# A change to a kernel

A Trainium2 kernel in Tile. Each change is traced through the code before it is run; then its result is given, and at the end why.

## The inputs

From the reference program:

~~~python
D_MODEL = 2048
BATCH = 1
SEQ = 256
DEPTH = 2
CTX_LEN = 256
GRID_W = 64
D_MIX = D_MODEL
HEAD_DIM = 128
ATTN_W = D_MIX // 2
N_HEADS = ATTN_W // HEAD_DIM
N_KV_HEADS = 2
GQA_GROUP = N_HEADS // N_KV_HEADS
KV_W = N_KV_HEADS * HEAD_DIM
POOL_W = D_MIX // 4
POOL_WINDOWS = (2, 4, 8, 16)
POOL_GROUPS = len(POOL_WINDOWS)
POOL_GC = POOL_W // POOL_GROUPS
FOURIER_W = D_MIX - ATTN_W - POOL_W
FOURIER_GROUPS = 4
FOURIER_GC = FOURIER_W // FOURIER_GROUPS
OFF_Q = 0
OFF_K = OFF_Q + ATTN_W
OFF_V = OFF_K + KV_W
OFF_POOL = OFF_V + KV_W
OFF_FOURIER = OFF_POOL + POOL_W
OFF_GATE = OFF_FOURIER + FOURIER_W
IN_W = OFF_GATE + D_MIX
Q_BLOCK = 128
ROPE_THETA = 10000.0
AXIS_ROT = HEAD_DIM // 2
EPS = 1e-6
kernel_name = "hybrid_gqa_pool_fourier_prefix_dit"
_drawn_inputs = setup_inputs
def setup_inputs(seed: int = 0) -> dict:
    key = jax.random.key(seed)
    ks = jax.random.split(key, 20)
    f32 = jnp.float32
    nrm = lambda k, shape: jax.random.normal(k, shape, f32)
    return {
        "x": nrm(ks[0], (BATCH, SEQ, D_MODEL)),
        "c": nrm(ks[1], (BATCH, D_MODEL)),
        "ctx": nrm(ks[2], (BATCH, CTX_LEN, D_MODEL)),
        "c_ctx": nrm(ks[3], (D_MODEL,)),
        "ada_w": nrm(ks[4], (DEPTH, D_MODEL, 3 * D_MODEL)) * (0.5 * D_MODEL ** -0.5),
        "ada_b": nrm(ks[5], (DEPTH, 3 * D_MODEL)) * 0.01,
        "norm_g": 1.0 + 0.02 * nrm(ks[6], (DEPTH, D_MODEL)),
        "w_in": nrm(ks[7], (DEPTH, D_MODEL, IN_W)) * (D_MODEL ** -0.5),
        "q_norm_g": 1.0 + 0.02 * nrm(ks[8], (DEPTH, HEAD_DIM)),
        "k_norm_g": 1.0 + 0.02 * nrm(ks[9], (DEPTH, HEAD_DIM)),
        "pool_w": nrm(ks[10], (DEPTH, POOL_GROUPS, POOL_GC, POOL_GC)) * (POOL_GC ** -0.5),
        "pool_scale": 1.0 + 0.02 * nrm(ks[11], (DEPTH, POOL_W)),
        "fourier_w": nrm(ks[12], (DEPTH, FOURIER_GROUPS, FOURIER_GC, FOURIER_GC)) * (FOURIER_GC ** -0.5),
        "w_out": nrm(ks[13], (DEPTH, D_MIX, D_MODEL)) * (D_MIX ** -0.5),
        "final_norm_g": 1.0 + 0.02 * nrm(ks[14], (D_MODEL,)),
    }
def setup_inputs(seed=0):
    import zlib
    import numpy as np
    out = dict(_drawn_inputs(seed))
    spreads = {}
    factors = {'ctx': 5.366,
     'ada_b': 8.0,
     'norm_g': 8.0,
     'q_norm_g': 8.0,
     'k_norm_g': 8.0,
     'pool_scale': 8.0,
     'final_norm_g': 2.787}
    for name, (base, spread) in spreads.items():
        noise = np.random.default_rng([zlib.crc32(name.encode()), seed]).standard_normal(out[name].shape)
        drawn = base * np.exp(spread * noise) if base else spread * noise
        out[name] = __import__('jax').numpy.asarray(drawn.astype(out[name].dtype))
    for name, factor in factors.items():
        out[name] = (out[name] * factor).astype(out[name].dtype)
    return out
~~~

## The kernel

This version passes the check below. Parts that the changes do not touch are left out, as marked.

~~~python
import math
from contextlib import ExitStack
import numpy as np
import concourse.bacc as bacc
import concourse.bass as bass
import concourse.tile as tile
from concourse import mybir
from concourse._compat import with_exitstack
from concourse.bass_utils import run_bass_kernel_spmd
F32 = mybir.dt.float32
F32R = mybir.dt.float32r
I32 = mybir.dt.int32
BF16 = mybir.dt.bfloat16
AF = mybir.ActivationFunctionType
ALU = mybir.AluOpType
AX = mybir.AxisListType
P = 128
D = 2048
KT = D // P
N = 256
C = 256
T = N + C
NH = 8
EPS = 1e-6
WINDOWS = (2, 4, 8, 16)
AHEAD = 400
ST = 4
KS = 8
ND = (0, 0, 0, 0, 0, 1, 1, 1, 1, 1)
KG = 4
NE = 3
DLOW = -60
LAG_K = 13.0
PFK, QK, Q0 = 2, 1, 1
RATE = 14
LOOK = 42
LATE = 40
WIDE = 3
TJ = 2
T2 = 11
LEAD = 3
LAG_S, LAG_T, LAG_E, LAG_Q = 4.3, 1.4, 5.6, 0.0
GROUPS = (1, 1, 2, 2, 2, 2, 2, 2, 1, 1)
LOW = -400
CHAIN = 200
PRE = 6
FILL = ((1.69, 1.5, 0.55, 1.43, 1.0), (0.04, 1.61, 0.01, 0.66, 0))
VB, VG, VF, VS, VC, VW = 0, 96, 128, 144, 152, 184
@with_exitstack
def backbone(
    ctx: ExitStack,
    tc: tile.TileContext,
    xT: bass.AP,
    vec: bass.AP,
    ada0: bass.AP,
    adar: bass.AP,
    wb: bass.AP,
    wg: bass.AP,
    wo: bass.AP,
    wot: bass.AP,
    fgr: bass.AP,
    wgs: bass.AP,
    gqk: bass.AP,
    pw: bass.AP,
    fw: bass.AP,
    rope: bass.AP,
    band: bass.AP,
    icnt: bass.AP,
    dft0: bass.AP,
    cc: bass.AP,
    ident: bass.AP,
    out: bass.AP,
):
    nc = tc.nc
    V, S, G, PE = nc.vector, nc.scalar, nc.gpsimd, nc.tensor
    const = ctx.enter_context(tc.tile_pool(name="const", bufs=1))
    hp = ctx.enter_context(tc.tile_pool(name="hp", bufs=1))
    ap_ = ctx.enter_context(tc.tile_pool(name="ap", bufs=1))
    wp = ctx.enter_context(tc.tile_pool(name="wp", bufs=3))
    t2p = ctx.enter_context(tc.tile_pool(name="t2p", bufs=T2))
    sp = ctx.enter_context(tc.tile_pool(name="sp", bufs=4))
    mm = ctx.enter_context(tc.tile_pool(name="mm", bufs=4, space=bass.MemoryType.PSUM))
    sm = ctx.enter_context(tc.tile_pool(name="sm", bufs=4, space=bass.MemoryType.PSUM))
    late = {"f4": ctx.enter_context(tc.tile_pool(name="f4p", bufs=4))}
    count = [0]
    def name(s):
        count[0] += 1
        return f"{s}_{count[0]}"
    def t2(s, shape=(P, 512), dt=F32):
        return t2p.tile(list(shape), dt, tag="t2", name=name(s))
    def mmt():
        return mm.tile([P, 512], F32, tag="mm", name=name("mm"))
    def smt():
        return sm.tile([P, 512], F32, tag="sm", name=name("sm"))
    vt = const.tile([P, VW], F32, name="vt")
    nc.sync.dma_start(vt, vec)
    abq = const.tile([P, 2, 2, KT, 2], F32, name="abq")
    xk = [ap_.tile([P, 4, T], F32, tag=f"A{g}", name=f"x0_{g}") for g in range(4)]
    def load_x(g, n):
        for j in range(0, 4, n):
            nc.sync.dma_start(xk[g][:, j : j + n], xT[:, 4 * g + j : 4 * g + j + n])
    idt = const.tile([P, P], F32, name="idt")
    ones = const.tile([P, P], F32, name="ones")
    V.memset(ones, 1.0)
    epst = const.tile([P, 1], F32, name="epst")
    V.memset(epst, EPS)
    acc = const.tile([P, 64, 2, 2], F32, name="acc")
    V.memset(acc, 0.0)
    ab = [const.tile([P, 2, KT, 2], F32, name=f"ab{l}") for l in range(2)]
    gate = [const.tile([P, KT, 2], F32, name=f"gate{l}") for l in range(2)]
# ... lines 111 to 114 left out
    def silu(dst, src, tmp):
        S.activation(tmp, src, AF.Tanh, scale=0.5)
        V.tensor_scalar(tmp, tmp, 1.0, 0.5, op0=ALU.add, op1=ALU.mult)
        V.tensor_mul(dst, tmp, src)
    def split(src, hi, lo):
        i = S.copy(hi, src)
        V.tensor_sub(lo, src, hi.bitcast(F32))
        return i
    def wpiece(ap, shape):
        with tc.high_priority(offset=ahead[0]):
            raw = wp.tile(list(shape), F32, tag="raw", name=name("raw"))
            nc.sync.dma_start(raw, ap)
            hi = wp.tile(list(shape), F32R, tag="whi", name=name("whi"))
            lo = wp.tile(list(shape), F32R, tag="wlo", name=name("wlo"))
            pace[0] = split(raw, hi, lo)
        return hi, lo
    pace = [None]
    ahead = [0]
    def store_cb(cvk, tp):
        PE.transpose(tp, cvk, idt)
        crow = t2("crow", (32, P))
        S.copy(crow, tp)
        dp = ctx.enter_context(tc.tile_pool(name="dp", bufs=1, space=bass.MemoryType.DRAM))
        cd = dp.tile([32, P], F32, name="cd")
        late["store"] = lambda: nc.sync.dma_start(cd, crow)
        late["cd"] = cd.rearrange("(v k) p -> v (k p)", v=2)
        late["gd"] = dp.tile([KT, P], F32, name="gd")
    def ada_units():
# ... lines 143 to 150 left out
        for seg in segs:
            h = seg[0][1]
            with tc.high_priority(offset=LOW):
                cbt = rp.tile([P, 2, 1024], F32, tag="cbt", bufs=1, name=name("cbt"))
                for v in range(2 if seg[0][0] < 48 else 1):
                    nc.sync.dma_start(cbt[:, v], late["cd"][v, 1024 * h : 1024 * h + 1024].partition_broadcast(P))
            for u, _ in seg:
                with tc.high_priority(offset=LOW):
                    raw = rp.tile([P, 1024], F32, tag="araw", bufs=3, name=name("araw"))
                    d = nc.sync.dma_start(raw, adar[u, h])
                    tc.add_manual_dep(
                        d.ins, pace[0].ins.name, mybir.DependencyInfo(mybir.DependencyClass.Sync, mybir.DependencyReason.DATA)
                    )
                    for v in range(2 if u < 48 else 1):
                        junk = rp.tile([P, 1024], BF16, tag="ajunk", bufs=1, name=name("ajunk"))
# ... lines 166 to 172 left out
    def fill(n=1):
        owed[0] += n
        while owed[0] >= 1 and done[0] < 128:
            owed[0] -= 1
            if next(ada, None) is not None:
                done[0] += 1
    def fill_to(n):
        while done[0] < n:
            fill()
        owed[0] = 0.0
    def ada_cols(dst, u0, b0):
        n = KT
        V.tensor_reduce(dst, acc[:, u0 : u0 + n].rearrange("p u h v -> p u v h"), axis=AX.X, op=ALU.add)
        V.tensor_add(dst, dst, adab[:, b0 : b0 + n].unsqueeze(2).to_broadcast([P, n, 2]))
    def scale_cols(dst, l):
        V.tensor_scalar(dst, dst, 1.0, None, op0=ALU.add)
        V.tensor_mul(dst, dst, ng[:, l * KT : (l + 1) * KT].unsqueeze(2).to_broadcast([P, KT, 2]))
    def rstd_row(ss, r):
        S.activation(r, ss, AF.Sqrt, bias=epst, scale=1.0 / D)
        V.reciprocal(r, r)
        return r
    def rsqrt_small(ss, n, final):
        v = sp.tile([P, n], F32, tag="nv", name=name("nv"))
        V.tensor_scalar(v, ss, 1.0 / P, EPS, op0=ALU.mult, op1=ALU.add)
        y = sp.tile([P, n], F32, tag="ny", name=name("ny"))
        t = sp.tile([P, n], F32, tag="nt", name=name("nt"))
        yi, vi = y.bitcast(I32), v.bitcast(I32)
        V.tensor_scalar(yi, vi, 1, None, op0=ALU.logical_shift_right)
        V.tensor_scalar(yi, yi, -1, 0x5F3759DF, op0=ALU.mult, op1=ALU.add)
        for i in range(3):
            f = final if i == 2 else 1.0
            V.scalar_tensor_tensor(t, y, -0.5 * f, y, op0=ALU.mult, op1=ALU.mult)
            V.tensor_mul(t, t, v)
            V.scalar_tensor_tensor(y, t, 1.5 * f, y, op0=ALU.add, op1=ALU.mult)
        return y
    class H:
        def __init__(self, nt, tag, rot=0):
            self.both = [hp.tile([P, 2, nt], F32R, tag=f"h{(k + rot) % KT}", name=name(tag)) for k in range(KT)]
            self.hi = [t[:, 0] for t in self.both]
            self.lo = [t[:, 1] for t in self.both]
    def make_h(h, k, x, rstd, l, vs=(0, 1)):
        xn = x if vs == (1,) else t2("xn", (P, T))
        al = slice(vs[0] * N, vs[-1] * N + N)
        V.tensor_mul(xn[:, al], x[:, al], rstd[:, al])
        for v in vs:
            c = slice(v * N, v * N + N)
            a1, a0 = ab[l][:, 1, k, v : v + 1], ab[l][:, 0, k, v : v + 1]
            if l == 1:
                S.activation(xn[:, c], xn[:, c], AF.Identity, bias=a0, scale=a1)
            else:
                V.tensor_scalar(xn[:, c], xn[:, c], a1, a0, op0=ALU.mult, op1=ALU.add)
        split(xn[:, al], h.hi[k][:, al], h.lo[k][:, al])
    class Side:
        def __init__(self):
            self.q, self.t = [], 0.0
        def add(self, key, gen, delay, after=None):
            self.q.append([key, gen, self.t + delay, after])
        def step(self, e):
            try:
                cost, lag = next(e[1])
                self.t += cost
                e[2] = self.t + lag
            except StopIteration:
                self.q.remove(e)
        def tick(self, dt):
            self.t += dt
            for e in self.q[:WIDE]:
                if e[2] <= self.t and not any(o[0] == e[3] for o in self.q):
                    self.step(e)
                    return
        def finish(self, key):
            while any(e[0] == key for e in self.q):
                self.step(self.q[0])
    side = Side()
    def b_piece(h, accs, kk, hi, lo, ks=0):
        for tt, a in enumerate(accs):
            c = slice(tt * P, tt * P + P)
            for j in range(2):
                k = 2 * kk + j
                mm3(a, h.hi[k][:, c], h.lo[k][:, c], hi[:, j], lo[:, j], k == ks, k == KT - 1)
                side.tick(0.64)
    def b_chunk(l, ch, h, ntt, nfill, ks=0):
        accs = [mmt() for _ in range(ntt)]
        for kk in range(ks // 2, 8):
            hi, lo = wpiece(wb[l, ch, kk], (P, 2, 512))
            b_piece(h, accs, kk, hi, lo, ks)
            fill(nfill)
        return accs
    def a_tile(w, h, order, nt, nfill, ks=0):
        a = mmt()
        for half in range(ks // 8, 2):
            j0 = max(0, ks - 8 * half)
            hi, lo = wpiece(w[half, :, j0:], (P, 8 - j0, P))
            for j in range(j0, 8):
                k = order[half * 8 + j]
                s0, s1 = half * 8 + j == ks, half * 8 + j == 15
                if nt == N:
                    PE.matmul(a.rearrange("p (s n) -> p s n", s=2), hi[:, j - j0], h.both[k][:, :, :N], start=s0, stop=False)
                    PE.matmul(a[:, :N], lo[:, j - j0], h.hi[k][:, :N], start=False, stop=s1)
                else:
                    mm3(a[:, :nt], hi[:, j - j0], lo[:, j - j0], h.hi[k][:, :nt], h.lo[k][:, :nt], s0, s1)
                if nt == T or j % 2:
                    side.tick(0.64)
            fill(nfill)
        return a
    def evac_tok(accs, ntt, ncol=512):
        hi, lo = pair8(ntt, (512,))
        with tc.high_priority(offset=AHEAD):
            for tt in range(ntt):
                split(accs[tt], hi[:, tt], lo[:, tt])
        return hi, lo
    def pair8(n, rest):
        q8 = late["q8"]
        if n == 4:
            return [q8.tile([P, n, *rest], F32R, tag="q8", name=name("q8")) for _ in range(2)]
        t = q8.tile([P, 2, n, *rest], F32R, tag="q8", name=name("q8"))
        return t[:, 0], t[:, 1]
    def mm3(o, ah, al, bh, bl, start=True, stop=True):
        PE.matmul(o, ah, bh, start=start, stop=False)
        PE.matmul(o, ah, bl, start=False, stop=False)
        PE.matmul(o, al, bh, start=False, stop=stop)
    def pool_branch(l, u, mixed, off, nst):
        nt = nst * N
        pwt, it, br = tabs["p"]
        prev = None
        def second(g, zs):
            y = smt()
            PE.matmul(y[:, :nt], pwt[:, g], zs, start=True, stop=True)
            for s in range(nst):
                V.scalar_tensor_tensor(
                    mixed[2][:, g, off + s * N : off + s * N + N], y[:, s * N : s * N + N], psc[:, l * 4 + g : l * 4 + g + 1], it[:, g],
                    op0=ALU.mult, op1=ALU.mult,
                )
        for g in range(4):
            z = smt()
            for s in range(nst):
                for mt in range(2):
                    for i in range(2):
                        PE.matmul(
                            z[:, s * N : s * N + N], u[i][:, 2 * s + mt, g * P : g * P + P], br[g][:, mt],
                            start=mt == 0 and i == 0, stop=mt == 1 and i == 1,
                        )
            zs = t2("z", (P, nt))
# ... lines 316 to 322 left out
    def f4(s, shape, dt=F32R):
        return late["f4"].tile(list(shape), dt, tag="f4", name=name(s))
    def fourier_loads(l):
        fwt = t2("fw", (P, 512))
        nc.sync.dma_start(fwt, fw[l])
        cct = t2("cct", (P, 2, P))
        nc.sync.dma_start(cct, cc)
        tabs.update(fw=(fwt, cct))
# ... lines 331 to 344 left out
    def fourier_tables(l):
# ... lines 346 to 348 left out
        dr = wp.tile([P, 2, N], F32, tag="raw", name=name("dft"))
# ... lines 350 to 355 left out
        for i in range(2):
            f = smt()
            PE.matmul(f, cct[:, i], fwt, start=True, stop=True)
            fs = 1.0 / math.sqrt(N * P)
            S.activation(fh[:, i], f, AF.Copy, scale=fs)
# ... lines 361 to 395 left out
    def rope_tables(l):
# ... lines 397 to 400 left out
        gc = const.tile([P, 2, P], F32, tag="gc", name=name("gc"))
        V.tensor_copy(gc, gt[:, 0:4:2])
        tb_ = []
        for w in range(2):
            tb = const.tile([P, 2, 2, P], F32, tag=f"tab{w}", name=name("tab"))
# ... lines 406 to 410 left out
    def head_rstd(raws, nh, final):
        ss = sp.tile([P, len(raws), nh], F32, tag="ss", name=name("ss"))
        for i, (tt, r) in enumerate(raws):
            sq = t2("sq", (P, nh, P))
            S.activation(sq, r.rearrange("p (h d) -> p h d", d=P), AF.Square)
            V.tensor_reduce(ss[:, i], sq, axis=AX.X, op=ALU.add)
        return rsqrt_small(ss.rearrange("p a b -> p (a b)"), len(raws) * nh, final)
    def rope_one(tt, r, nh, w):
# ... lines 419 to 434 left out
    def evac_raw(accs):
        res = []
        with tc.high_priority(offset=AHEAD):
            for tt, a in enumerate(accs):
                r = t2("raw")
                S.copy(r, a)
                res.append((tt, r))
        return res
    def k_prep(kraw, kT):
# ... lines 444 to 449 left out
        for (tt, r), ko in zip(kraw, kos):
            tp = smt()
            for hh in range(2):
                PE.transpose(tp[:, hh * P : hh * P + P], ko[:, hh], idt)
            c = slice(tt * P, tt * P + P)
            split(tp[:, : 2 * P].rearrange("p (h n) -> p h n", h=2), kT[0][:, :, c], kT[1][:, :, c])
            yield 0.21, 0.8
    def q_prep(qraw, qT, rq):
        rq.append(head_rstd(qraw, 4, P ** -0.5))
        for tt, r in qraw:
            qo = rope_one(tt, r, 4, 0)
            yield 0.0, 3.0 if tt == 0 else 1.0
            tp = smt()
            for hh in range(4):
                PE.transpose(tp[:, hh * P : hh * P + P], qo[:, hh], idt)
            c = slice(tt * P, tt * P + P)
            split(tp.rearrange("p (h n) -> p h n", h=4), qT[0][:, :, c], qT[1][:, :, c])
            yield 0.43, 0.0
    def attention(g, qt, qT, rq, kT, vv, mixed, off):
        rq = rq[0]
        kts = range(4) if qt < 2 else range(2, 4)
        k0, nk = kts[0] * P, len(kts) * P
        c = slice(qt * P, qt * P + P)
        ck = slice(k0, k0 + nk)
        cg = slice(g * P, g * P + P)
        ps = []
        nm = sp.tile([P, 3, 4], F32, tag="nm", name=name("nm"))
        for h in range(4):
            s = smt()
            mm3(s[:, :nk], qT[0][:, h, c], qT[1][:, h, c], kT[0][:, g, ck], kT[1][:, g, ck])
            V.tensor_reduce(nm[:, 0, h : h + 1], s[:, :nk], axis=AX.X, op=ALU.max, negate=True)
            V.tensor_mul(nm[:, 1, h : h + 1], nm[:, 0, h : h + 1], rq[:, 4 * qt + h : 4 * qt + h + 1])
            p = t2("p")
            S.activation(
                p[:, :nk], s[:, :nk], AF.Exp, bias=nm[:, 1, h : h + 1], scale=rq[:, 4 * qt + h : 4 * qt + h + 1],
                accum_out=nm[:, 2, h : h + 1],
            )
            V.reciprocal(nm[:, 2, h : h + 1], nm[:, 2, h : h + 1])
            S.activation(p[:, :nk], p[:, :nk], AF.Copy, scale=nm[:, 2, h : h + 1])
            ps.append(p)
            yield 0.64 * nk / T, LAG_S if h == 3 else LAG_Q
        o = smt()
        prev = None
        def pv(i, kt, ph, pl):
            mm3(o, vv[0][:, kt, cg], vv[1][:, kt, cg], ph, pl, i == 0, i == len(kts) - 1)
        for i, kt in enumerate(kts):
            tp = smt()
            for h in range(4):
                PE.transpose(tp[:, h * P : h * P + P], ps[h][:, i * P : i * P + P], idt)
            ph, pl = t2("pth", (P, 512), F32R), t2("ptl", (P, 512), F32R)
            split(tp, ph, pl)
            if prev:
                yield 0.43, 0.0
                pv(*prev)
                yield 0.64, LAG_T
            else:
                yield 0.43, LAG_T + 0.5
            prev = (i, kt, ph, pl)
        pv(*prev)
        S.copy(mixed[g][:, :, off + qt * P : off + qt * P + P], o.rearrange("p (h n) -> p h n", h=4))
        yield 0.64, 0.0
    def layer(l, h, xs, chunk0):
# ... lines 512 to 520 left out
        for g in (2, 3) if l == 0 else ():
            mixed[g] = ap_.tile([P, 4, T], F32, tag=f"A{g}", name=name("mix"))
        ahead[0] = AHEAD
        u = evac_tok(accs, ntt)
        eg = {m: gate_evac(a, nt) for m, a in early.items()}
        side.add("pool", pool_branch(l, u, mixed, off, nst), LAG_E)
        side.add("ft", fourier_tables(l), 0.0)
        if l == 1:
            side.finish("ss")
            mc = make_ctx()
            next(mc)
        def gated(m, th):
            mx = mixed[m // 4][:, m % 4, off : off + nt]
            V.scalar_tensor_tensor(mx, mx, 0.5, th, op0=ALU.mult, op1=ALU.mult)
        accs = b_chunk(l, 1, h, ntt, FILL[l][0], KS if l == 0 else 0)
        side.finish("pool")
        side.finish("ft")
        for m, th in eg.items():
            gated(m, th)
        if l == 0:
            with tc.high_priority(offset=AHEAD):
                for tt in range(ntt):
                    V.tensor_add(part[:, tt], part[:, tt], accs[tt])
            accs = [part[:, tt] for tt in range(ntt)]
        u = evac_tok(accs, ntt)
        if l == 0:
            mixed[1] = ap_.tile([P, 4, T], F32, tag="A1", name=name("mix"))
        if l == 1:
            list(mc)
        side.add("four", fourier_branch(l, u, mixed, off, nst), LAG_E)
        accs = b_chunk(l, 2, h, 4, FILL[l][1])
        side.finish("four")
        kT = f4("kh", (P, 2, T)), f4("kl", (P, 2, T))
        vv = f4("vh", (P, 4, 2 * P)), f4("vl", (P, 4, 2 * P))
        kraw = []
        with tc.high_priority(offset=AHEAD):
            for tt, a in enumerate(accs):
                r = t2("kraw", (P, 256))
                S.copy(r, a[:, 0:256])
                kraw.append((tt, r))
                split(a[:, 256:512], vv[0][:, tt], vv[1][:, tt])
        side.add("k", k_prep(kraw, kT), 0.0)
        if l == 0:
            for i in range(NE):
                m, gp = 8 + NE + i, gpart[:, i]
                a = a_tile(wg[l, m], h, list(range(KT)), nt, FILL[l][3], KG)
                with tc.high_priority(offset=AHEAD):
                    V.tensor_add(gp, gp, a)
                gated(m, gate_evac(gp, nt))
                eg[m] = None
            mixed[0] = ap_.tile([P, 4, T], F32, tag="A0", name=name("mix"))
        for g in range(2):
            accs = b_chunk(l, 3 + g, h, ntt, FILL[l][2])
            qraw = evac_raw(accs)
            if l == 0:
                side.finish("a0")
                qT = pair8(4, (T,))
            else:
                qT = [a.rearrange("p a (b n) -> p (a b) n", b=2) for a in pair8(2, (2 * N,))]
            rq = []
            side.add(f"q{g}", q_prep(qraw, qT, rq), LAG_E, "k")
            for qt in range(ntt):
                side.add(f"a{g}", attention(g, qt, qT, rq, kT, vv, mixed, off), 0.0, f"q{g}")
        korder = list(range(8, 16)) + list(range(8))
        for m in korder:
            if m not in eg:
                th = gate_evac(a_tile(wg[l, m], h, list(range(KT)), nt, FILL[l][3]), nt)
                if m < 8:
                    side.finish(f"a{m // 4}")
                gated(m, th)
        m = H(nt, "m", 8)
        for k in korder:
            split(mixed[k // 4][:, k % 4, off : off + nt], m.hi[k], m.lo[k])
        if l == 0:
            xs = [None] * 4
            for g in (2, 3, 0, 1):
                xs[g] = ap_.tile([P, 4, T], F32, tag=f"A{g}", name=name("x1"))
                nc.sync.dma_start(xs[g], xT[:, 4 * g : 4 * g + 4])
        fill_to(32 if l == 0 else 128)
        ada_cols(gate[l], 0 if l == 0 else 48, l * 48 + 32)
        if l == 1:
            return out_tok(xs, m, korder)
        accv = t2("accv", (P, nt))
        rstd = const.tile([P, nt], F32, tag="rstd", name=name("rstd"))
        def finish(k, a, ss_):
            n0, n1 = ss_[0] * N, ss_[-1] * N + N
            for s in ss_:
                x = xs[k // 4][:, k % 4, s * N : s * N + N]
                V.scalar_tensor_tensor(x, a[:, s * N - n0 : s * N - n0 + N], gate[l][:, k, s : s + 1], x, op0=ALU.mult, op1=ALU.add)
            x = xs[k // 4][:, k % 4, n0:n1]
            sq = accv[:, n0:n1] if k == 0 else t2("sq", (P, nt))[:, n0:n1]
            S.activation(sq, x, AF.Square)
            if k == 1:
                dum = sp.tile([P, 1], F32, tag="dum", name=name("dum"))
                S.activation(dum, sq[:, 0:1], AF.Sqrt)
            if 0 < k < KT - 1:
                V.tensor_add(accv[:, n0:n1], accv[:, n0:n1], sq)
            elif k:
                def total():
                    ss = smt()[:, : n1 - n0]
                    PE.matmul(ss, ones, accv[:, n0:n1], start=True, stop=False)
                    PE.matmul(ss, ones, sq, start=False, stop=True)
                    rstd_row(ss, rstd[:, n0:n1])
                return total
        for k in range(KT - nst + 1):
            total = finish(k, a_tile(wo[k], m, korder, nt, FILL[l][4]), range(nst))
            if k == 10:
                pool_tables(1)
                rope_tables(1)
        k = KT - 1
        ws = [wpiece(wo[k, half], (P, 8, P)) for half in range(2)]
        for s in range(2):
            a = mmt()
            c = slice(s * N, s * N + N)
            for half, (hi, lo) in enumerate(ws):
                for j in range(8):
                    kk = korder[half * 8 + j]
                    mm3(a[:, :N], hi[:, j], lo[:, j], m.hi[kk][:, c], m.lo[kk][:, c], half + j == 0, half * 8 + j == 15)
                    if s == 1 and half == 0 and j == TJ:
                        late["between"](xs, rstd, total)
            total = finish(k, a, (s,))
        def later():
            yield 0.0, 3.0
            total()
            yield 0.4, 0.0
        side.add("ss", later(), 0.0)
        return xs, rstd
    def out_tok(xs, m, korder):
        q8, rp = late["q8"], late["rp"]
        res = [q8.tile([P, D], F32, tag="q8", name=name("res")) for _ in range(2)]
        grow = rp.tile([P, D], F32, tag="cbt", bufs=1, name="grow")
        frow = [rp.tile([P, 1024], F32, tag="araw", bufs=3, name=name("frow")) for _ in range(2)]
# ... lines 653 to 655 left out
        gc = sp.tile([P, KT], F32, tag="gcol", bufs=1, name="gcol")
        V.tensor_copy(gc, gate[1][:, :, 0])
        PE.transpose(gp[:KT, :P], gc, idt)
        gr = t2("gr", (KT, P))
        S.copy(gr, gp[:KT, :P])
        nc.sync.dma_start(late["gd"], gr)
        nc.sync.dma_start(grow, late["gd"].rearrange("k p -> (k p)").partition_broadcast(P))
        dum = sp.tile([P, 1], F32, tag="dum", name=name("dum"))
        S.activation(dum, epst, AF.Sqrt)
        def turn():
            for g in range(4):
                for tt in range(2):
                    tp = smt()
                    for j in range(4):
                        PE.transpose(tp[:, j * P : j * P + P], xs[g][:, j, tt * P : tt * P + P], idt)
                    S.copy(res[tt][:, 512 * g : 512 * g + 512], tp)
                    yield 0.43, 1.0
        side.add("turn", turn(), 2.0)
        rt = [sp.tile([P, 2], F32, tag=f"rt{tt}", bufs=1, name=f"rt{tt}") for tt in range(2)]
        ss = [sp.tile([P, 4], F32, tag=f"ssq{tt}", bufs=1, name=f"ssq{tt}") for tt in range(2)]
        def rows(a, tt, kk, hi, lo):
            c = slice(tt * P, tt * P + P)
            for j in range(2):
                k = korder[2 * kk + j]
                mm3(a, m.hi[k][:, c], m.lo[k][:, c], hi[:, j], lo[:, j], 2 * kk + j == 0, 2 * kk + j == KT - 1)
                side.tick(0.64)
        def evac(a, ch, tt):
            c = slice(512 * ch, 512 * ch + 512)
# ... lines 684 to 689 left out
            if ch < 3:
                S.activation(sq, x, AF.Square, accum_out=ss[tt][:, ch : ch + 1])
                V.tensor_mul(x, x, f)
                if ch == 2:
                    r = rt[tt]
                    V.tensor_reduce(r[:, 0:1], ss[tt][:, :3], axis=AX.X, op=ALU.add)
                    V.tensor_scalar(r[:, 0:1], r[:, 0:1], 1.0 / D, EPS, op0=ALU.mult, op1=ALU.add)
                return
            r = rt[tt]
            V.scalar_tensor_tensor(sq, x, 1.0, x, op0=ALU.mult, op1=ALU.mult, accum_out=ss[tt][:, 3:4])
            S.activation(r[:, 1:2], ss[tt][:, 3:4], AF.Sqrt, bias=r[:, 0:1], scale=1.0 / D)
            V.reciprocal(r[:, 1:2], r[:, 1:2])
            for q in (0, 3, 1, 2):
                cq_ = slice(512 * q, 512 * q + 512)
                o = res[tt][:, cq_]
                if q == 3:
                    V.scalar_tensor_tensor(o, o, r[:, 1:2], f, op0=ALU.mult, op1=ALU.mult)
                elif q == 2:
                    V.tensor_scalar(o, o, r[:, 1:2], None, op0=ALU.mult)
                else:
                    S.activation(o, o, AF.Copy, scale=r[:, 1:2])
                (nc.sync if q > 1 else nc.scalar).dma_start(out[tt, :, cq_], o)
        for ch in range(3):
            accs = [mmt() for _ in range(2)]
            for kk in range(8):
                hi, lo = wpiece(wot[ch, kk], (P, 2, 512))
                for tt in range(2):
                    rows(accs[tt], tt, kk, hi, lo)
            if ch == 0:
                side.finish("turn")
            for tt in range(2):
                evac(accs[tt], ch, tt)
        accs = [mmt() for _ in range(2)]
        ws = []
        for i in range(8 + LEAD):
            if i < 8:
                if i % 5 < 2:
                    with tc.high_priority(offset=ahead[0]):
                        raw = wp.tile([P, 2, 512], F32, tag="raw", name=name("raw"))
                        nc.sync.dma_start(raw, wot[3, i])
                        hi, lo = f4("whi", (P, 2, 512)), f4("wlo", (P, 2, 512))
                        split(raw, hi, lo)
                    ws.append((hi, lo))
                else:
                    ws.append(wpiece(wot[3, i], (P, 2, 512)))
                rows(accs[0], 0, i, *ws[i])
            if i == 7:
                evac(accs[0], 3, 0)
            if i >= LEAD:
                rows(accs[1], 1, i - LEAD, *ws[i - LEAD])
        evac(accs[1], 3, 1)
    def gate_evac(a, nt):
        with tc.high_priority(offset=AHEAD):
            th = t2("th", (P, nt))
            g = a[:, :nt]
            if nt == N:
                g = t2("gs", (P, N))
                S.copy(g, a[:, N:])
                V.tensor_add(g, g, a[:, :N])
            S.activation(th, g, AF.Tanh, scale=0.5)
            V.scalar_tensor_tensor(th, th, 1.0, g, op0=ALU.add, op1=ALU.mult)
        return th
    for g in range(3):
        load_x(g, 2)
    cq = [f4("cq", (P, 2, 512), F32) for _ in range(2)]
    h0 = H(T, "h")
    def startup():
        st = tc.tile_pool(name="st", bufs=ST)
        with st as st:
            cs = st.tile([P, KT, 32], F32, tag="cs", bufs=1, name="cs")
            V.memset(cs, 0.0)
            ctmp = st.tile([P, 2 * KT], F32, tag="ctmp", bufs=1, name="ctmp")
            cv = vt[:, VC : VC + 2 * KT]
            S.activation(ctmp, cv, AF.Tanh, scale=0.5)
            dum = sp.tile([P, 1], F32, tag="dum", name="dum0")
            root = S.activation(dum, ctmp[:, 0:1], AF.Sqrt, bias=epst, scale=0.0)
            V.tensor_scalar(ctmp, ctmp, 1.0, 0.5, op0=ALU.add, op1=ALU.mult)
            V.tensor_mul(cs[:, :, 0:2], ctmp.rearrange("p (k v) -> p k v", v=2), cv.rearrange("p (k v) -> p k v", v=2))
            cvk = st.tile([P, 2, KT], F32, tag="cvk", bufs=1, name="cvk")
            V.tensor_copy(cvk, cs[:, :, 0:2].rearrange("p k v -> p v k"))
            rstd = const.tile([P, T], F32, tag="rstd", name="rstd0")
            ss = [smt(), mmt()]
            def stats(g):
                q = [t2("sq") for _ in range(4)]
                for j in range(4):
                    x = xk[g][:, j]
                    if j == 3:
                        V.tensor_mul(q[j], x, x)
                    else:
                        i = S.activation(q[j], x, AF.Square)
                        if g == 0 and j == 0:
                            tc.add_manual_dep(
                                i.ins, root.ins.name, mybir.DependencyInfo(mybir.DependencyClass.NoSync, mybir.DependencyReason.DATA)
                            )
                    if j % 2:
                        V.tensor_add(q[j - 1], q[j - 1], q[j])
                pairs = [(o, c, j) for o, c in zip(ss, halves) for j in (0, 2)]
                for o, c, j in pairs if g == 3 else sorted(pairs, key=lambda e: e[2]):
                    PE.matmul(o[:, :N], ones, q[j][:, c], start=g == 0 and j == 0, stop=g == 3 and j == 2)
            halves = [slice(v * N, v * N + N) for v in range(2)]
            def norm():
                stats(3)
                for o, c in zip(ss, halves):
                    S.activation(rstd[:, c], o[:, :N], AF.Sqrt, bias=epst, scale=1.0 / D)
                for c in halves:
                    V.reciprocal(rstd[:, c], rstd[:, c])
                V.tensor_scalar(adab[:, KT : 2 * KT], adab[:, KT : 2 * KT], 1.0, None, op0=ALU.add)
            first = [mmt() for _ in range(4)]
            early = {}
            gfirst = [smt() for _ in range(NE)]
            accs = []
            part = ap_.tile([P, 4, T], F32, tag="A1", name="part")
            gpart = ap_.tile([P, 4, T], F32, tag="A0", name="gpart")
            backlog, jobs = [], []
            def rows(ready, ch, bs, k, i, b, s0, s1):
                for t, a in enumerate(bs):
                    c = slice(t * P, t * P + P)
                    for n_, (x_, w_) in enumerate(((h0.hi[k], b[0]), (h0.hi[k], b[1]), (h0.lo[k], b[0]))):
                        backlog.append((ready, a, x_[:, c], w_[:, i], s0 and n_ == 0, s1 and n_ == 2))
            def pick(ap, w, k0, n):
                return wpiece(ap[k0 // 2, :, k0 % 2 : k0 % 2 + n], (P, n, w))
            def main(ready, ch, k0, n):
                if ch == 0 and k0 == 0:
                    accs.extend(mmt() for _ in range(4))
                b = pick(wb[0, ch], 512, k0, n)
                for i in range(n):
                    k = k0 + i
                    rows(ready, ch, accs if ch == 0 else first, k, i, b, k == 0, k == (KT if ch == 0 else KS) - 1)
            def gates(ready, w, k0, n):
                if w == 1 and k0 == 0:
                    early.update({8 + i: smt() for i in range(NE)})
                e = pick(wgs[w], NE * P, k0, n)
                for i in range(n):
                    k = k0 + i
                    for t in range(NE):
                        c = slice(t * P, t * P + P)
                        o = early[8 + t] if w else gfirst[t]
                        for n_, (x_, w_) in enumerate(((h0.hi[k], e[0]), (h0.lo[k], e[0]), (h0.hi[k], e[1]))):
                            backlog.append((ready, o, w_[:, i, c], x_, k == 0 and n_ == 0, k == (KT if w else KG) - 1 and n_ == 2))
            def save(dst, src):
                for t, a in enumerate(src):
                    S.copy(dst[:, t], a)
            def work(n):
                while n > 0 and (backlog or jobs):
                    while jobs and len(backlog) < LOOK:
                        f, *a = jobs.pop(0)
                        f(*a)
                    if not backlog or backlog[0][0] > now[0]:
                        return
                    _, o, lt, r, s0, s1 = backlog.pop(0)
                    PE.matmul(o, lt, r, start=s0, stop=s1)
                    if s1 and o is first[-1]:
                        save(part, first)
                    if s1 and o is gfirst[-1]:
                        save(gpart, gfirst)
                    n -= 1
            now = [0]
            def queue(ready, k0, gs):
                for f, kl in ((main, KS), (gates, KG)):
                    jobs.append((f, ready, (k0 < kl) == (f is main), k0, gs))
                for f, kl in ((main, KS), (gates, KG)):
                    if k0 + gs == kl:
                        for k in range(0, kl, 2):
                            jobs.append((f, ready, f is gates, k, 2))
            k0 = 0
            start = [sum(GROUPS[:j]) * P * 4096 for j in range(len(GROUPS))]
            def dvec(j):
                gs, k0, n = GROUPS[j], sum(GROUPS[:j]), P * GROUPS[j] * 1024
                for e in range(ND[j]):
                    if ND[j - 1] < ND[j] and not used[e]:
                        used[e] = True
                        for v in range(2):
                            nc.sync.dma_start(cq[e][:, v], late["cd"][v, 1536 - 512 * e : 2048 - 512 * e].partition_broadcast(P))
                    raw = st.tile([P, 2 * gs, 512], F32, tag="a0", name=name("a0"))
                    pi = start[j] + (3 - e) * n
                    nc.sync.dma_start(raw, ada0[pi : pi + n].rearrange("(p b r) -> p b r", b=2 * gs, r=512))
                    with tc.high_priority(offset=DLOW):
                        for q in range(2 * gs):
                            for v in range(2):
                                V.scalar_tensor_tensor(
                                    t2("junk") if v == 0 else raw[:, q], raw[:, q], 1.0, cq[e][:, v], op0=ALU.mult, op1=ALU.mult,
                                    accum_out=abq[:, e, q // gs, k0 + q % gs, v : v + 1],
                                )
            used = [False, False]
            def piece(j, kk):
                n, w_ = P * GROUPS[j] * 1024, 256 * GROUPS[j]
                raw = st.tile([P, 4, w_], F32, tag="a0", name=name("a0"))
                pi = start[j] + kk * n
                nc.sync.dma_start(raw, ada0[pi : pi + n].rearrange("(p k n) -> p k n", k=4, n=w_))
                return raw
            def ada_part(a, raw, kk, first_, last, w_):
                for i in range(4):
                    PE.matmul(
                        a[32 * i : 32 * i + 32, :w_], cs[:, 4 * kk + i], raw[:, i], start=first_, stop=last, tile_position=(0, 32 * i)
                    )
            def warm(n):
                for _ in range(n):
                    PE.matmul(first[3][:, :P], ones, ones, start=True, stop=True)
            with tc.manual_schedule(engines={mybir.EngineType.PE}):
                for g in range(3):
                    stats(g)
                for j, gs in enumerate(GROUPS):
                    a = smt()
                    w_ = 256 * gs
                    npc = 4 - ND[j]
                    raws = []
                    for kk in range(npc):
                        if j == 0 and kk == 1:
                            load_x(3, 1)
                        if j == 1 and kk == 3:
                            late["store"]()
                        if kk == npc - 1 and j + 1 < len(GROUPS):
                            dvec(j + 1)
                        raws.append(piece(j, kk))
                        now[0] = 4 * j + kk + 4 - npc
                        if kk + 4 - npc == (PFK if j else 3):
                            queue(4 * j + 4 + (QK if j else Q0), k0, gs)
                        if j == 0 and kk == 2:
                            norm()
                        if j == 0 and kk == 3:
                            nc.sync.dma_start(idt, ident)
                        ada_part(a, raws[kk], kk, kk == 0, kk == npc - 1, w_)
                        if j == 1 and kk < 2:
                            warm(3 - 2 * kk)
                        work(RATE * gs // 2)
                    with tc.high_priority(offset=CHAIN if j == 0 else 0):
                        ev = t2("ev")
                        S.copy(ev[:, :w_], a[:, :w_])
                        if j:
                            work(4)
                        else:
                            warm(3)
                        for q in range(2 * gs):
                            PE.transpose(a[:, q * P : q * P + P], ev[:, q * P : q * P + P], idt)
                        if j:
                            work(4)
                        else:
                            store_cb(cvk, a[:32, 2 * P : 3 * P])
                            warm(2)
                        red = sp.tile([P, 2, gs, 2], F32, tag="red", name=name("red"))
                        V.tensor_reduce(
                            red.rearrange("p w k v -> p (w k) v"), a[:, :w_].rearrange("p (q g r) -> p q r g", g=4, r=32)[:, :, 0:2, :],
                            axis=AX.X, op=ALU.add,
                        )
                        dst = ab[0][:, :, k0 : k0 + gs]
                        bias = adab[:, : 2 * KT].rearrange("p (w k) -> p w k", w=2)[:, :, k0 : k0 + gs]
                        for e in range(ND[j]):
                            V.tensor_add(red, red, abq[:, e, :, k0 : k0 + gs])
                        V.tensor_add(dst, red, bias.unsqueeze(3).to_broadcast([P, 2, gs, 2]))
                        V.tensor_mul(dst[:, 1], dst[:, 1], ng[:, k0 : k0 + gs].unsqueeze(2).to_broadcast([P, gs, 2]))
                        for i in range(gs):
                            k = k0 + i
                            for vs in ((0,), (1,)) if k == 0 else ((0, 1),):
                                make_h(h0, k, xk[k // 4][:, k % 4], rstd, 0, vs)
                    k0 += gs
                now[0] = 10 ** 6
                work(LATE)
                pool_tables(0)
                fourier_loads(0)
                work(10 ** 6)
                rope_tables(0)
        late["q8"] = ctx.enter_context(tc.tile_pool(name="q8p", bufs=2))
        late["rp"] = ctx.enter_context(tc.tile_pool(name="rp", bufs=2))
        fill(PRE)
        return accs, early, part, gpart
    def between(xs, rstd, total):
        fill_to(96)
        ada_cols(ab[1][:, 0], 16, 48)
        ada_cols(ab[1][:, 1], 32, 64)
        scale_cols(ab[1][:, 1], 1)
        late["h1"] = h1 = H(T, "h")
        total()
        for k in range(KT):
            make_h(h1, k, xs[k // 4][:, k % 4], rstd, 1, (0,))
    late["between"] = between
    xs, rstd = layer(0, h0, None, startup)
    h1 = late["h1"]
    x1, rstd1 = xs, rstd
    def make_ctx():
        for k in (8, 9, 10, 11, 12, 13, 14, 15, 0, 1, 2, 3, 4, 5, 6, 7):
            make_h(h1, k, x1[k // 4][:, k % 4], rstd1, 1, (1,))
            if k in (11, 15):
                yield
    late["make_ctx"] = make_ctx
    layer(1, h1, xs, lambda: (b_chunk(1, 0, h1, 2, 0), {}, None, None))
def _order():
    h = N // 2
    return np.concatenate([np.arange(h + 1), N - np.arange(1, h)])
# ... lines 978 to 1010 left out
    def cols(a):
        return a.reshape(-1, P).T
# ... lines 1013 to 1021 left out
        a0 = np.concatenate([ada_w[0, :, :D][:, c], ada_w[0, :, D : 2 * D][:, c]], 1)
# ... lines 1023 to 1037 left out
    def sw(g):
        return g.reshape(2, 2, 2, 32)[:, :, ::-1].reshape(2, P)
# ... lines 1040 to 1045 left out
_NAMES = ["xT", "vec", "ada0", "adar", "wb", "wg", "wo", "wot", "fgr", "wgs", "gqk", "pw", "fw", "rope", "band", "icnt", "dft0", "cc", "ident"]
def _result(y):
    return np.ascontiguousarray(y.reshape(N, D)[np.argsort(_order())]).reshape(1, N, D)
def kernel(**inputs):
# ... lines 1050 to 1052 left out
    for n in _NAMES:
        a = arrays[n]
        feeds[f"in_{n}"] = a
        args[n] = nc.dram_tensor(f"in_{n}", a.shape, mybir.dt.from_np(a.dtype), kind="ExternalInput").ap()
    args["out"] = nc.dram_tensor("out_0", (2, P, D), F32, kind="ExternalOutput").ap()
# ... lines 1058 to 1062 left out
~~~

## The check

Each version is built for the chip and then run in the instruction-level simulator with its race detector on. The run must end, and the outputs must be finite and agree with the reference within bounds. A version can fail by a data race, a semaphore race, a deadlock, NaN or inf, wrong values, a read of memory that it has not written, or a refusal by the build. The simulator fills memory that was never written with NaN and refuses most reads of bytes that still belong to an earlier tile. Tile gives a tile its slot at its first write; tiles of one tag take their slots in the order in which the code first writes them, while other ready work may be reordered; a deadlock over slots is found when the kernel is built.

## Change 1, to the kernel above

~~~diff
--- before.py
+++ after.py
@@ -25,9 +25,9 @@
 WINDOWS = (2, 4, 8, 16)
 AHEAD = 400
 ST = 4
-KS = 8
+KS = 4
 ND = (0, 0, 0, 0, 0, 1, 1, 1, 1, 1)
-KG = 4
+KG = 2
 NE = 3
 DLOW = -60
 LAG_K = 13.0
@@ -578,7 +578,7 @@
             else:
                 qT = [a.rearrange("p a (b n) -> p (a b) n", b=2) for a in pair8(2, (2 * N,))]
             rq = []
-            side.add(f"q{g}", q_prep(qraw, qT, rq), LAG_E, "k")
+            side.add(f"q{g}", q_prep(qraw, qT, rq), LAG_E + (1.5 if l == 0 else 0.0), "k")
             for qt in range(ntt):
                 side.add(f"a{g}", attention(g, qt, qT, rq, kT, vv, mixed, off), 0.0, f"q{g}")
         korder = list(range(8, 16)) + list(range(8))
@@ -749,8 +749,8 @@
             S.activation(th, g, AF.Tanh, scale=0.5)
             V.scalar_tensor_tensor(th, th, 1.0, g, op0=ALU.add, op1=ALU.mult)
         return th
-    for g in range(3):
-        load_x(g, 2)
+    for g in range(4):
+        load_x(g, 2 if g < 3 else 1)
     cq = [f4("cq", (P, 2, 512), F32) for _ in range(2)]
     h0 = H(T, "h")
     def startup():
@@ -884,18 +884,18 @@
                     )
             def warm(n):
                 for _ in range(n):
-                    PE.matmul(first[3][:, :P], ones, ones, start=True, stop=True)
+                    PE.matmul(gfirst[0][:, :P], ones, ones, start=True, stop=True)
             with tc.manual_schedule(engines={mybir.EngineType.PE}):
+                warm(10)
                 for g in range(3):
                     stats(g)
+                norm()
                 for j, gs in enumerate(GROUPS):
                     a = smt()
                     w_ = 256 * gs
                     npc = 4 - ND[j]
                     raws = []
                     for kk in range(npc):
-                        if j == 0 and kk == 1:
-                            load_x(3, 1)
                         if j == 1 and kk == 3:
                             late["store"]()
                         if kk == npc - 1 and j + 1 < len(GROUPS):
@@ -904,11 +904,11 @@
                         now[0] = 4 * j + kk + 4 - npc
                         if kk + 4 - npc == (PFK if j else 3):
                             queue(4 * j + 4 + (QK if j else Q0), k0, gs)
-                        if j == 0 and kk == 2:
-                            norm()
                         if j == 0 and kk == 3:
                             nc.sync.dma_start(idt, ident)
                         ada_part(a, raws[kk], kk, kk == 0, kk == npc - 1, w_)
+                        if j == 0 and kk < 3:
+                            warm(2)
                         if j == 1 and kk < 2:
                             warm(3 - 2 * kk)
                         work(RATE * gs // 2)
~~~

### Trace

1. The diff, in order.
 - `KS` 8 to 4: how many k of chunk 1 go into `first` (four "mm" PSUM tiles) before `save(part, first)`; `part` has tag A1.
 - `KG` 4 to 2: the same for `gfirst` (three "sm" tiles) and `gpart`, tag A0.
 - Delay of side key `q{g}`: +1.5 when l == 0.
 - `load_x`: group 3 is loaded up front, one k per DMA, into `xk[3]` (tag A3).
 - `warm` writes `gfirst[0]` (sm) instead of `first[3]` (mm).
 - `warm(10)` before `stats`; `norm()` before the group loop; `load_x(3, 1)` and the later `norm()` go; `warm(2)` after `ada_part` for j == 0, kk < 3.

2. Side delay: `add` stores `self.t + delay`, and `finish` steps entries regardless of time. The change only moves the points at which generators emit code. `attention` is still gated by `after`, and `rq` is appended in the first step of `q_prep`. This closes.

3. Loads and `norm`: does `stats(3)` read `xk[3]` before anything writes it? All four `load_x` calls now precede `startup`, so the DMAs are the writers. `rstd` is written before any `make_h`, and `adab` gets its +1 before `V.tensor_add(dst, red, bias...)`. In `stats`, start falls at g == 0 and stop at g == 3, both still in order. Nothing is wrong here.

4. `warm` on `gfirst[0]`: operands `ones` are memset earlier, and each matmul has start and stop. The last warm calls come at j == 1, kk < 2. `warm(3 - 2 * kk)` at j = 1, kk = 1 is emitted before `work`, and the real group opens with `k == 0 and n_ == 0`, a start. By the Trainium skill's page on PSUM, that start clears the written bits of the bank and overwrites, so warm values in the first columns do not survive. Does the early claim of a sm slot starve others? Slots: `gfirst[0]`, `ss[0]`, then `a` of j = 0, making three of four. `ss[0]` is freed by the Sqrt in `norm`. It fits.

5. Index arithmetic of `queue` with KS = 4 and KG = 2. GROUPS sums are 0, 1, 2, 4, 6, 8, 10, 12, 14, 15, 16. For k0 < KS `main` gets ch 1, otherwise ch 0; at k0 + gs == 4 (j = 2) ch 0 is queued for k = 0 and 2. For `gates`, w = 0 when k0 < 2; at j = 1 (1 + 1 == 2) w = 1 is queued for k = 0, n = 2, ahead of j = 2's k0 = 2. Both thresholds are hit exactly, and starts precede continuations. Later, `b_chunk(..., KS)` starts at kk = 2, k = 4, and `a_tile(..., KG)` at j0 = 2 with `s0` at k = 2. All sixteen k are covered. The packing of `wgs` is in lines left out.

6. Storage of the saves. `xk[g]` has tag `A{g}` in `ap_`, bufs=1; `gpart` also has tag A0 and `part` tag A1. `gpart` therefore receives its slot, at its first write in `save(gpart, gfirst)`, only once every reader of `xk[0]` is done. Its last readers are `make_h(h0, k, xk[k // 4][:, k % 4], ...)` for k = 2 and 3, that is group j = 2 (k0 = 2, gs = 2). Question: can `save(gpart, gfirst)` now be needed before group 2 has made its h?

7. Emission on PE, which `tc.manual_schedule(engines={mybir.EngineType.PE})` keeps in written order.
 - j = 0, kk = 3: `queue(5, 0, 1)` gives 12 `first` matmuls and 9 `gfirst` matmuls for k = 0.
 - j = 1: now is 4, 5, 6, 7, and RATE * 1 // 2 = 7. At kk = 1, 2, 3, 7 + 7 + 7 = 21 are emitted, all of k = 0. At kk = 2 `queue(9, 1, 1)` adds `main` ch 1 k = 1 (12), `gates` w = 0 k = 1 (9), then `gates` w = 1 k = 0, 1 (18). These wait for now >= 9, so both `work(4)` calls of j = 1 emit none of them.
 - j = 2: now is 8, 9, 10, 11 and the rate is 14. kk = 0 emits none. kk = 1 emits 12 `first` and 2 `gfirst`. kk = 2 emits the remaining 7 `gfirst`; the last has `k == KG - 1`, so `save(gpart, gfirst)` is emitted; then 7 matmuls go to `early[8]`, `early[9]` and `early[10]`.
 All this precedes the transposes of `a` for j = 2, which come after the kk loop.

8. Slots of "sm" at the first `early[8]` matmul: `gfirst[0]`, `gfirst[1]`, `gfirst[2]` and `a` of j = 2 (first written at kk = 0) are all four. `a` of j = 2 is released only after its transposes and `V.tensor_reduce(red...)`. The `gfirst` tiles are released by the copies `S.copy(dst[:, t], a)`, all of which write `gpart`.

9. The circle. `early[8]` waits for a `gfirst` slot; that waits for the copies into `gpart`; those wait for tag A0, held by `xk[0]` until `make_h` of k = 2 and 3; that needs `ab[0]` columns 2 and 3, from `PE.transpose(a[:, ...], ev...)` of j = 2; those transposes stand behind `early[8]` on PE. Is there another free slot? The sm pool has bufs=4 and `ss[0]` is already counted out, so no. Could the transposes pass ahead? The manual PE order prevents it.

10. Test against the old constants, to check the reasoning. With KG = 4 the w = 0 accumulation ends with k = 3, queued at j = 2 with ready 13, so it is emitted in j = 3, after group 2's transposes; A0 is free by then. With KS = 8 `first` ends with k = 7, queued at j = 4 with ready 21, in j = 5, after `xk[1]`'s last `make_h`. The constants 4 and 8 match tags A0 and A1 exactly, and the circle is absent there.

11. The same fault stands on the other half. With KS = 4, `first` ends at k = 3, ready 13, in j = 3 or soon after; `save(part, first)` needs A1, held by `xk[1]` until k = 7 in j = 4. `accs` needs the mm slots of `first`, all four being full. This would stop PE as well if its matmuls fall before group 4's transposes, but the A0 circle comes first.

12. Weighing: sync edges are generated by the framework, and the new warm and norm positions close in steps 3 and 4. The slot circle of step 9 does not depend on timing, since PE order is fixed and both pools are full. The forecast is a deadlock over slots, found when the kernel is built, with `early[8]` in sm and `gpart` in A0 as the two waiting tiles.

Verdict before the run: it deadlocks (chance of passing: 4 in 100).

### Result

The version deadlocked.

~~~text
DeadlockException: Deadlock detected!
Tile gpart_152 (needed by I-431, InstTensorCopy from kernel.py::831) is waiting for a slot of tag 'A0' of pool 'ap' (bufs=1); all of that tag's slots are held by x0_0_85.
Tile sm_69_341 (needed by I-434, InstMatmult from kernel.py::840) is waiting for a slot of tag 'sm' of pool 'sm' (bufs=4); all of that tag's slots are held by sm_25_148, sm_26_149, sm_27_150, sm_79_385.
Tile whi_102_506 (needed by I-508, InstTensorCopy from kernel.py::120) is waiting for a slot of tag 'whi' of pool 'wp' (bufs=3); all of that tag's slots are held by whi_73_346, whi_84_420, whi_87_437.
Tile a0_108_553 (needed by I-554, InstDMACopy from kernel.py::878) is waiting for a slot of tag 'a0' of pool 'st' (bufs=4); all of that tag's slots are held by a0_104_523, a0_89_447, a0_95_487, a0_96_493.
Tile raw_119_645 (needed by I-646, InstDMACopy from kernel.py::126) is waiting for a slot of tag 'raw' of pool 'wp' (bufs=3); all of that tag's slots are held by raw_101_504, raw_105_544, raw_110_586.
If the tiles on a line above must be live at the same time, raise bufs= for their tag or give some of them another tag.
  line 1058, in kernel: with tile.TileContext(nc) as tc:
~~~

## Trying a fix

Step 9 found it: `gpart_152` waits for A0, held by `x0_0_85`; `sm_69_341`, an `early` tile, waits behind `gfirst` (`sm_25_148` to `sm_27_150`) and `a` (`sm_79_385`). `KG` is restored to 4, and `KS` to 8 for step 11's A1 twin.

~~~diff
--- before.py
+++ after.py
@@ -26,7 +26,7 @@
 AHEAD = 400
 ST = 4
-KS = 4
+KS = 8
 ND = (0, 0, 0, 0, 0, 1, 1, 1, 1, 1)
-KG = 2
+KG = 4
 NE = 3
 DLOW = -60
~~~

With 4 and 8 the saves follow the matmuls of k = 3 and k = 7, emitted after the transposes that let `make_h` release `xk[0]` and `xk[1]`. The early loads, early `norm`, `warm` on `gfirst[0]` and longer delay stay. Three `gfirst` tiles and one `a` still fit the four sm slots. The remaining risk is a later slot circle from the moved side steps, hidden so far; it weighs little. Chance of passing: 88 in 100.

The patched version passed the check.

The pass confirms that the A0 circle is gone and that the loads, `norm`, `warm` and delay can stand; it does not prove either constant alone, and the patched version was not run on a chip. The patch cures the fault but gives up the earlier saves of `KS = 4` and `KG = 2`. The other place is the tag of `part` and `gpart`, if memory allows slots apart from `xk`; that space was not tested.

## Why change 1 failed

A tile gets a slot of its tag only when the previous holder's last use is done, and that use must not need work placed in PE's fixed order behind a matmul that waits, directly or through a copy into the new tile, for that tile. The message gives the holders, the code the order. Before the change, `KG = 4` and `KS = 8` put each save after the last `make_h` on its tag's input. The whi, a0 and raw lines are probably the queues behind the circle.

On a chip. The build stops while the instructions are being ordered, so no program exists and nothing reaches a chip.

The trace in hindsight. The forecast was right, by the real cause. Steps 7 to 9 decided it: their counts recount correctly and the message's A0 and sm lines match. Steps 7 and 9 rested on reading `manual_schedule` as keeping PE order; the message agrees. The packing of `wgs` in step 5 lay in left-out lines. The second circle of step 11, left conditional, recounts as present in the failing version: the visits of group 3 from now = 13 issue 24 `first` and 18 `early` matmuls, so `work(4)` puts `accs` ahead of that group's transposes while A1 is held. No run showed it alone. The patched version, with `KS = 8`, lacks it; `KG` alone restored was not run.

To carry over. When a constant moves a save earlier into a tag that an input tile still holds, list that tile's last reader and check whether it depends on work placed, in fixed PE order, behind the matmul that waits for the saved tile's PSUM slot.
